# A change to a kernel

A Trainium2 kernel in raw Bass. Each change is traced through the code before it is run; then its result is given, and at the end why.

## The inputs

From the reference program:

~~~python
D_MODEL = 2048
BATCH = 1
SEQ = 128
DEPTH = 2
DEC_BATCH = 1
DEC_SEQ = 128
PAST_LEN = 128
GRID_W = 64
HEAD_DIM = 64
BLK = 128
A_HEADS = 8
A_KV_HEADS = 2
A_GROUP = A_HEADS // A_KV_HEADS
WIN = 128
DIFF_HEADS = 4
DIFF_V_DIM = 2 * HEAD_DIM
NA_HEADS = 8
NA_ROWS = 8
NA_COLS = 16
F_GROUPS = 4
F_GROUP_W = 128
N_BRANCH = 4
BR_W = A_HEADS * HEAD_DIM
IN_W = A_HEADS * HEAD_DIM + 2 * A_KV_HEADS * HEAD_DIM + 2 * DIFF_HEADS * 2 * HEAD_DIM + DIFF_HEADS * DIFF_V_DIM + 3 * NA_HEADS * HEAD_DIM + F_GROUPS * F_GROUP_W
N_GROUPS = 4
EXP_PER_GROUP = 4
N_EXPERTS = N_GROUPS * EXP_PER_GROUP
TOP_K = 2
D_EXPERT = 256
ROPE_BASE = 10000.0
EPS = 1e-6
NEG = -1e30
kernel_name = 'hybrid_diffusion_prefix_trunk_step'
F32 = jnp.float32
_drawn_inputs = setup_inputs
def setup_inputs(seed: int = 0) -> dict:
    key = jax.random.key(seed)
    ks = iter(jax.random.split(key, 40))
    def nrm(shape, scale=1.0):
        return jax.random.normal(next(ks), shape, F32) * scale
    D = D_MODEL
    return {
        'x_prompt': nrm((BATCH, SEQ, D)),
        'x_sample': nrm((DEC_BATCH, DEC_SEQ, D)),
        'cache_attn_k': nrm((DEC_BATCH, DEPTH, PAST_LEN, A_KV_HEADS, HEAD_DIM)),
        'cache_attn_v': nrm((DEC_BATCH, DEPTH, PAST_LEN, A_KV_HEADS, HEAD_DIM)),
        'cache_diff_k': nrm((DEC_BATCH, DEPTH, PAST_LEN, DIFF_HEADS, 2, HEAD_DIM)),
        'cache_diff_v': nrm((DEC_BATCH, DEPTH, PAST_LEN, DIFF_HEADS, DIFF_V_DIM)),
        'cache_na_k': nrm((DEC_BATCH, DEPTH, PAST_LEN, NA_HEADS, HEAD_DIM)),
        'cache_na_v': nrm((DEC_BATCH, DEPTH, PAST_LEN, NA_HEADS, HEAD_DIM)),
        'c': nrm((DEC_BATCH, D)),
        'c_ctx': nrm((D,)),
        'w_mod': nrm((DEPTH, D, 6 * D), D ** -0.5),
        'b_mod': nrm((DEPTH, 6 * D), 0.01),
        'norm1_g': 1.0 + nrm((DEPTH, D), 0.05),
        'w_in': nrm((DEPTH, D, IN_W), D ** -0.5),
        'attn_sink': nrm((DEPTH, A_HEADS)),
        'diff_lambda': nrm((DEPTH, 4, HEAD_DIM), 0.1),
        'diff_sub_g': 1.0 + nrm((DEPTH, DIFF_V_DIM), 0.05),
        'na_rpb': nrm((DEPTH, NA_HEADS, 2 * NA_ROWS - 1, 2 * NA_COLS - 1), 0.1),
        'w_branch': nrm((DEPTH, N_BRANCH, BR_W, D), BR_W ** -0.5),
        'w_gate': nrm((DEPTH, D, N_BRANCH * D), D ** -0.5),
        'b_gate': nrm((DEPTH, N_BRANCH * D), 0.01),
        'w_out': nrm((DEPTH, D, D), D ** -0.5),
        'norm2_g': 1.0 + nrm((DEPTH, D), 0.05),
        'w_router_group': nrm((DEPTH, D, N_GROUPS), D ** -0.5),
        'b_router_group': nrm((DEPTH, N_GROUPS), 0.01),
        'w_router_expert': nrm((DEPTH, D, N_EXPERTS), D ** -0.5),
        'b_router_expert': nrm((DEPTH, N_EXPERTS), 0.01),
        'w_exp_gate': nrm((DEPTH, N_EXPERTS, D, D_EXPERT), D ** -0.5),
        'w_exp_up': nrm((DEPTH, N_EXPERTS, D, D_EXPERT), D ** -0.5),
        'w_exp_down': nrm((DEPTH, N_EXPERTS, D_EXPERT, D), D_EXPERT ** -0.5),
        'final_g': 1.0 + nrm((D,), 0.05),
    }
def setup_inputs(seed=0):
    import zlib
    import numpy as np
    out = dict(_drawn_inputs(seed))
    spreads = {}
    factors = {'b_gate': 3.48,
     'b_router_group': 3.093,
     'attn_sink': 8.0,
     'na_rpb': 2.879,
     'b_router_expert': 3.01}
    for name, (base, spread) in spreads.items():
        noise = np.random.default_rng([zlib.crc32(name.encode()), seed]).standard_normal(out[name].shape)
        drawn = base * np.exp(spread * noise) if base else spread * noise
        out[name] = __import__('jax').numpy.asarray(drawn.astype(out[name].dtype))
    for name, factor in factors.items():
        out[name] = (out[name] * factor).astype(out[name].dtype)
    return out
~~~

## The kernel

This version passes the check below. Parts that the changes do not touch are left out, as marked.

~~~python
import math
from contextlib import ExitStack
import numpy as np
import concourse.bass as bass
from concourse import mybir
F32 = mybir.dt.float32
F32R = mybir.dt.float32r
U32 = mybir.dt.uint32
I32 = mybir.dt.int32
ALU = mybir.AluOpType
ACT = mybir.ActivationFunctionType
AX = mybir.AxisListType
P = 128
TILES = 2
PROMPT, SAMPLE = 0, 1
COLS = 512
KB = 4
# ... lines 18 to 20 left out
HALF = 2
HALVES = KB // HALF
HD = 64
# ... lines 24 to 27 left out
def need(engine, semaphore, count):
    if not (isinstance(count, int) and count <= 0):
        engine.wait_ge(semaphore, count)
class Cursor:
    def __init__(self):
        self.at = {}
        self.loop = None
        self.first = False
    def next(self, name):
        k = self.at.get(name, 0)
        self.at[name] = k + 1
        if self.loop is None:
            return k
        register, first, start, rates = self.loop
        return (register - first) * rates.get(name, 0) + k
    def done(self, name):
        k = self.next(name)
        self.at[name] -= 1
        return k
    def parity(self, name, slots):
        return self.at.get(name, 0) % slots
    def rounds(self, engine, count, body, left_out=None):
# ... lines 50 to 60 left out
        with engine.Fori(1, count) as i:
# ... lines 62 to 68 left out
def shape_constants():
# ... lines 70 to 90 left out
    which = np.tile(np.arange(16, dtype=np.float32), (P, 1))
    group = np.tile(np.arange(16, dtype=np.float32) // 4, (P, 1))
    order = np.stack([t, t + P], 1).astype(np.float32)
    earlier = (t[:, None] < t[None, :]).astype(np.float32)
    places_in_order = np.concatenate([np.tile(np.arange(2 * P, dtype=np.float32), (P, 1)), earlier], 1)
    parts = {"ident": ident, "rope": rope, "fourier": fourier, "mirror": mirror, "mask": mask,
             "which": which, "group": group, "fold": fold, "order": order}
    places, at = {}, 0
# ... lines 99 to 102 left out
def trunk(nc, io, places, sizes):
    D = io["x_prompt"].shape[2]
    DEPTH = io["attn_sink"].shape[0]
    NK = D // P
    NE, DE, IN_W = sizes
    NCH = D // COLS
    MODS = 6 * D // COLS
    UPC = NK // KB
    FIRST = 2 * D // COLS
    def mod_stage(l, stage):
        spans = {"fourier": [(l, MODS - 4, MODS - 3)], "attention": [(l, MODS - 3, MODS)]}
        if l + 1 < DEPTH:
            spans = {"fourier": [(l, MODS - 4, MODS - 2)], "attention": [(l, MODS - 2, MODS), (l + 1, 0, 4)],
                     "norm": [(l + 1, 4, FIRST)]}
# ... lines 117 to 121 left out
    STAGES = ("fourier", "attention", "norm", "turn back")
# ... lines 123 to 135 left out
    with ExitStack() as ctx:
# ... lines 137 to 152 left out
        by_token_t = place("by_token_t", [P, NK, TILES, P], at=spot[0] - 16384)
# ... lines 154 to 182 left out
        full = place("full", [P, 2, COLS], at=full_at)
# ... lines 184 to 193 left out
        mod = place("mod", [P, 2, MODS * 4, 2])
        gains = place("gains", [P, 2 * DEPTH, NK])
        scale_t = place("scale_t", [P, NK, TILES])
# ... lines 197 to 231 left out
        one = constant("which")[:, 1:2]
        fold = const[:, places["fold"][0]:places["fold"][0] + 2]
        banks = [ctx.enter_context(nc.psum_tensor(f"bank{i}", [P, 512], F32)) for i in range(8)]
        turn_banks, mod_bank = banks[5:7], banks[7]
        back_banks = (turn_banks, (banks[4], mod_bank))
        def sem(name):
            return ctx.enter_context(nc.semaphore(name))
        raw_in = [sem(f"raw_in{i}") for i in range(RAW_SLOTS)]
        high_ready, unit_used = sem("high_ready"), sem("unit_used")
        low_ready = [sem(f"low_ready{i}") for i in range(RAW_SLOTS)]
        chunk_read, gate_ready = sem("chunk_read"), sem("gate_ready")
        mod_in = [sem(f"mod_in{i}") for i in range(MOD_SLOTS)]
        dense_in = [sem(f"dense_in{i}") for i in range(2)]
        dense_used, dense_summed, dense_stored = sem("dense_used"), sem("dense_summed"), sem("dense_stored")
        mod_used, mod_copied, mod_turned, mod_stored = sem("mod_used"), sem("mod_copied"), sem("mod_turned"), sem("mod_stored")
        hid_turned, hid_high_ready, hid_stored = sem("hid_turned"), sem("hid_high_ready"), sem("hid_stored")
        start_in, start_turned, cond_sig, cond_ready = sem("start_in"), sem("start_turned"), sem("cond_sig"), sem("cond_ready")
# ... lines 249 to 254 stand in the diff
        lam_sum_ready, lam_exp_ready = sem("lam_sum_ready"), sem("lam_exp_ready")
        hankel_ready = sem("hankel_ready")
        f_first, f_copied, f_second = sem("f_first"), sem("f_copied"), sem("f_second")
        qk_turned, qk_ready = sem("qk_turned"), sem("qk_ready")
        scored, top_ready, exp_ready, weights_ready = sem("scored"), sem("top_ready"), sem("exp_ready"), sem("weights_ready")
        p_turned, p_ready, pv_done, out_high, out_low = sem("p_turned"), sem("p_ready"), sem("pv_done"), sem("out_high"), sem("out_low")
        sub_squares, sub_mean, sub_root, sub_ready, sub_turned = sem("sub_squares"), sem("sub_mean"), sem("sub_root"), sem("sub_ready"), sem("sub_turned")
        row_summed, row_ready = sem("row_summed"), sem("row_ready")
        merged_turned, merged_high, merged_low = sem("merged_turned"), sem("merged_high"), sem("merged_low")
        routed, route_top, route_exp, comb_ready = sem("routed"), sem("route_top"), sem("route_exp"), sem("comb_ready")
        gate_diag_ready, mixer_diag_ready = sem("gate_diag_ready"), sem("mixer_diag_ready")
        final_in, final_scaled, out_stored, cache_stored = sem("final_in"), sem("final_scaled"), sem("out_stored"), sem("cache_stored")
        x_ready = sem("x_ready")
        numbers_in, keys_ready, keys_spread, sort_ready = sem("numbers_in"), sem("keys_ready"), sem("keys_spread"), sem("sort_ready")
        unsort_turned, unsort_ready, comb_sorted = sem("unsort_turned"), sem("unsort_ready"), sem("comb_sorted")
        back_turned, back_copied = sem("back_turned"), sem("back_copied")
        sort_summed, slots_high, slots_low = sem("sort_summed"), sem("slots_high"), sem("slots_low")
        slots_kept = sem("slots_kept")
        windows_ready, window_high, window_low = sem("windows_ready"), sem("window_high"), sem("window_low")
        out_sorted_high, out_back, added = sem("out_sorted_high"), sem("out_back"), sem("added")
# ... lines 275 to 288 left out
        GROUPS = [(j, b, t, g) for j, (b, t) in enumerate(jobs()) for g in range(2)]
        NG = len(GROUPS)
        TURNS = [(n_blocks(b, t) + 3) // 4 for b, t in jobs()]
        def keys(t):
            return 2 if t == SAMPLE else 1
        def score_row(g, r, t):
            return banks[2 * (g % 2) + r % 2], r // 2 * P * keys(t)
        def value_cols(b, head):
            return (head // 4 * HD, HD) if b == "A" else ((head * P, P) if b == "B" else (head * HD, HD))
        V_AT = {"A": AV, "B": BV, "C": CV}
# ... lines 299 to 304 stand in the diff
            at = Cursor()
            def load(src, width=COLS):
                slot = at.parity("unit", RAW_SLOTS)
                at.next("unit")
                need(sp, low_ready[slot], at.next(f"in{slot}") * HALVES)
                sp.dma_start(raw_w[:, slot, :, 0:width], src).then_inc(raw_in[slot], 16)
            def load_mod(l, c):
                for j in range(UPC):
                    slot = at.parity("mod_unit", MOD_SLOTS)
                    need(sp, mod_used, at.next("mod_unit") - MOD_SLOTS + 1)
                    sp.dma_start(mod_w[:, slot, :, :], unit("w_mod", (c + l * MODS) * UPC + j)).then_inc(mod_in[slot], 16)
            def load_dense(slots, c, j):
                slot = at.parity("dense", 2)
                need(sp, dense_used, at.next("dense") - 1)
                sp.dma_start(slots[slot], unit("w_mod", c * UPC + j)).then_inc(dense_in[slot], 16)
            def load_mods(chunks):
                need(sp, unit_used, (at.done("unit") - UPC) * HALVES if chunks else 0)
# ... lines 322 to 345 left out
            for l in range(DEPTH):
# ... lines 347 to 377 left out
                def mixers():
# ... lines 379 to 381 left out
                    for name, a, n in (("new_attn_k", AK, 128), ("new_attn_v", AV, 128), ("new_diff_k", BK, 512),
                                       ("new_diff_v", BV, 512), ("new_na_k", CK, 512), ("new_na_v", CV, 512)):
                        dst = io[name][0, l]
                        dst = dst.rearrange("s h m d -> s (h m d)") if name == "new_diff_k" else dst.rearrange("s h d -> s (h d)")
                        sp.dma_start(dst, proj[:, PROMPT, a:a + n]).then_inc(cache_stored, 16)
# ... lines 387 to 395 left out
                def gates(n):
                    for b in range(4):
# ... lines 398 to 401 left out
                        if b == 0:
# ... lines 403 to 406 left out
                            need(sp, bg_ready, r)
# ... lines 408 to 431 left out
                def routing():
                    sp.dma_start(numbers[:, :], io["numbers"]).then_inc(numbers_in, 16)
                    load_mods(mod_stage(l, "norm") + mod_stage(l, "turn back"))
                def experts(i):
                    for h in range(2):
                        for j in range(UPC):
                            slot = at.parity("unit", RAW_SLOTS)
                            at.next("unit")
                            need(sp, low_ready[slot], at.next(f"in{slot}") * HALVES)
# ... lines 441 to 456 left out
        def _(act):
            at = Cursor()
            def split_high(width=COLS):
# ... lines 460 to 463 left out
                for h in range(HALVES):
                    need(act, unit_used, (u - SPLIT_SLOTS) * HALVES + h + 1)
                    ks = slice(h * HALF, (h + 1) * HALF)
                    act.activation(high_w[:, part, ks, 0:width], raw_w[:, slot, ks, 0:width], ACT.Copy).then_inc(high_ready, 1)
            def split_early(half):
# ... lines 469 to 472 left out
                ks = slice(half * HALF, (half + 1) * HALF)
                act.activation(high_w[:, part, ks, :], raw_w[:, slot, ks, :], ACT.Copy).then_inc(high_ready, 1)
                if half == HALVES - 1:
                    at.next("unit")
                    at.next(f"in{slot}")
            def mods_done():
                act.wait_ge(mod_used, mods_done.units)
            mods_done.units = UPC * FIRST
            def root_mean_square():
                for t in range(TILES):
                    act.activation(normed[:, t, :], x[:, t, :], ACT.Square, accum_out=sum_sq[:, t:t + 1]).then_inc(squares, 1)
# ... lines 484 to 493 stand in the diff
            act.activation(sig[:, 0, 0:2 * NK], mod_bank[:, 0:2 * NK], ACT.Sigmoid).then_inc(cond_sig, 1)
            act.wait_ge(x_ready, 32)
            root_mean_square()
            act.wait_ge(pick_in, 16)
            act.activation(pick[:, :, :], proj[0:36, 0, 0:4 * P].rearrange("p (b n) -> p b n", b=4), ACT.Copy).then_inc(pick_ready, 1)
            for l in range(DEPTH):
# ... lines 500 to 506 stand in the diff
                    for t in range(TILES):
                        dst, src = proj[:, t, bass.ds(col, width)], banks[copy_proj.pair * 2 + t][:, 0:width]
                        if isinstance(col, int) and col == AQ:
                            dst = dst.rearrange("p (h a d) -> p a h d", a=2, d=HD)
                            src = src.rearrange("p (a h d) -> p a h d", a=2, d=HD)
                        copied = act.activation(dst, src, ACT.Copy)
                        if t == 0:
                            continue
                        copied.then_inc(chunk_read, 1)
# ... lines 516 to 537 left out
                def out_copy(first, step, t, source, scale=1.0):
                    n = at.next("out")
                    dst = br_high[:, first:first + step * (source.shape[1] - 1) + 1:step, t, :]
                    act.activation(dst, source, ACT.Copy, scale=scale).then_inc(out_high, 1)
                for t in (SAMPLE, PROMPT):
                    n = at.next("fourier")
                    act.wait_ge(f_first, n + 1)
                    for g in range(2):
                        for part, scale in ((0, 1.0 / P), (1, -1.0 / P)):
                            src = banks[g][:, :].rearrange("p (g c n) -> p g c n", g=2, c=2)[:, :, part, :]
                            dst = e_buf[:, t, g * 512:(g + 1) * 512].rearrange("p (g c n) -> p g c n", g=2, c=2)[:, :, part, :]
                            copied = act.activation(dst, src, ACT.Copy, scale=scale)
# ... lines 550 to 554 left out
                def copy_qk(j):
# ... lines 556 to 558 left out
                    for i in range(TURNS[j]):
                        n = min(4, n_blocks(b, t) - 4 * i)
                        act.wait_ge(qk_turned, at.next("qk") + 1)
                        act.activation(qk_t[:, j % 2, 4 * i:4 * i + n, :],
                                       turn_banks[i % 2][:, 0:n * P].rearrange("p (k n) -> p k n", n=P), ACT.Copy,
                                       scale=HD ** -0.5 if i == 0 else 1.0).then_inc(qk_ready, 1)
                def exps(G):
# ... lines 566 to 572 left out
                    for r in range(4):
                        bank, c = score_row(G, r, t)
                        k = 4 * (G % 2) + r
                        done = act.activation(e_buf[:, G % 2, r * w:(r + 1) * w], bank[:, c:c + w], ACT.Exp,
                                              bias=neg_top[:, k:k + 1], accum_out=esum[:, k:k + 1])
                    done.then_inc(exp_ready, 1)
                def copy_p(G):
# ... lines 580 to 582 left out
                    need(act, pv_done, NG * l + G)
                    for h in range((n + 3) // 4):
                        m = min(4, n - 4 * h)
                        copied = act.activation(p_t[:, 4 * h:4 * h + m, :],
                                                turn_banks[h][:, 0:m * P].rearrange("p (k n) -> p k n", n=P), ACT.Copy)
# ... lines 588 to 592 left out
                for G, (j, b, t, g) in enumerate(GROUPS):
# ... lines 594 to 600 left out
                    elif g == 1:
# ... lines 602 to 610 left out
                        out_copy(4, 1, t, banks[4][:, :].rearrange("p (k n) -> p k n", n=P), scale=sub_g[:, l:l + 1])
# ... lines 612 to 615 left out
                def sigmoids(b, after, done_s, width=COLS):
                    act.wait_ge(unit_used, (at.done("unit") - after) * HALVES)
                    need(act, chunk_read, at.done("chunk") - 1)
# ... lines 619 to 623 left out
                def gates(n):
                    for b in range(4):
                        for j in range(UPC):
                            if b == 0 and j == 2:
                                r = at.next("bg")
                                act.wait_ge(bg_in, r * 32 + 32)
                                need(act, unit_used, (at.done("unit") - 3) * HALVES)
# ... lines 631 to 643 left out
                def mixer_row_copy(i):
                    t, g = i // KB, i % KB
                    act.wait_ge(row_summed, 2 * ROWS * l + i + 1)
                    act.activation(mixer_row[:, t, g * COLS:(g + 1) * COLS], turn_banks[i % 2][:, :], ACT.Copy).then_inc(row_ready, 1)
                def merged_copies():
                    for t in range(TILES):
                        act.wait_ge(merged_turned, at.next("merged") + 1)
                        act.activation(merged_t_high[:, :, t, :], turn_banks[t][:, :].rearrange("p (k n) -> p k n", n=P), ACT.Copy).then_inc(merged_high, 1)
                def w_out_splits():
                    for m in range(NCH):
                        split_high()
                        at.next("chunk")
                at.rounds(act, NCH, gates, W_OUT_SLOTS | {"chunk": NCH, "merged": TILES})
                split_high()
                split_high()
                merged_copies()
                split_high()
                split_high()
                at.at["chunk"] += NCH
# ... lines 663 to 669 stand in the diff
                for i in range(2):
                    copy_back(i)
                act.wait_ge(route_top, 2 * l + 1)
                for t in range(TILES):
                    done = act.activation(route[:, t, 64:68], route[:, t, 0:4], ACT.Exp, bias=route[:, t, 41:42],
                                          accum_out=route[:, t, 42:43])
                done.then_inc(route_exp, 1)
                act.wait_ge(route_top, 2 * l + 2)
                act.activation(route[:, :, 43:44], route[:, :, 43:44], ACT.Exp).then_inc(route_exp, 1)
                for i in range(2, 2 * KB):
                    copy_back(i)
                mods_done.units += UPC * len(mod_stage(l, "norm") + mod_stage(l, "turn back"))
# ... lines 682 to 690 left out
                def unsort_copies():
                    act.wait_ge(unsort_turned, l + 1)
                    for h in range(2):
                        act.activation(unsort[:, 2 * h:2 * h + 2, :, :].rearrange("p g t n -> p (g t n)"), turn_banks[h][:, :], ACT.Copy).then_inc(unsort_ready, 1)
# ... lines 695 to 698 left out
                def gate_values(pair, after):
                    act.wait_ge(unit_used, (at.done("unit") - after) * HALVES)
                    need(act, chunk_read, at.done("chunk") - 1)
# ... lines 702 to 704 left out
                def hid_copy(e):
                    act.wait_ge(hid_turned, at.next("hid") + 1)
                    act.activation(hid_high[:, :, :, :].rearrange("p k t n -> p (k t n)")[:, bass.ds(e * 512, 512)],
                                   turn_banks[hid_copy.bank][:, :], ACT.Copy).then_inc(hid_high_ready, 1)
# ... lines 709 to 749 left out
                def sorted_out(pair, after):
                    n = at.next("sorted_out")
                    act.wait_ge(unit_used, (at.done("unit") - after) * HALVES)
                    need(act, out_back, n)
# ... lines 754 to 772 left out
        def _(dve):
            at = Cursor()
            def split_low(width=COLS, beside=None):
                slot, part = at.parity("unit", RAW_SLOTS), at.parity("unit", SPLIT_SLOTS)
                u = at.next("unit")
                for h in range(HALVES):
                    dve.wait_ge(high_ready, u * HALVES + h + 1)
                    ks = slice(h * HALF, (h + 1) * HALF)
# ... lines 781 to 792 left out
            def dense_product(acc, weights, row, fresh):
                if fresh:
                    return dve.tensor_scalar(acc, weights, row, None, ALU.mult)
                return dve.scalar_tensor_tensor(acc, weights, row, acc, ALU.mult, ALU.add)
            def dense_store(layer, c, chunks, sums):
                dve.wait_ge(dense_summed, at.next("dense_store") + 1)
                own = mod[:, layer, bass.ds(4 * c, 4 * chunks), :]
                dve.tensor_tensor(own, own, sums.rearrange("p (k w) -> p k w", w=2), ALU.add).then_inc(dense_stored, 1)
            def split_early(half):
                slot, part, u = at.parity("unit", RAW_SLOTS), at.parity("unit", SPLIT_SLOTS), at.done("unit")
                dve.wait_ge(high_ready, u * HALVES + half + 1)
                ks = slice(half * HALF, (half + 1) * HALF)
# ... lines 805 to 808 left out
            def mod_copy():
                m = at.next("mod_copy")
                dve.wait_ge(mod_used, m * UPC + UPC)
                need(dve, mod_turned, m)
                dve.tensor_copy(mod_sums[:, :], mod_bank[:, :]).then_inc(mod_copied, 1)
            def mod_store(layer, c):
                m = at.next("mod_store")
                dve.wait_ge(mod_turned, m + 1)
                own = mod[:, layer, bass.ds(c * 4, 4), :]
                dve.tensor_tensor(own, own, mod_bank[:, 0:8].rearrange("p (k w) -> p k w", w=2), ALU.add).then_inc(mod_stored, 1)
# ... lines 819 to 826 left out
            def root_mean_square():
                n = at.next("norm")
                dve.wait_ge(squares, 2 * n + 2)
                dve.tensor_scalar(sum_sq, sum_sq, 1.0 / D, EPS, ALU.mult, ALU.add)
# ... lines 831 to 833 left out
            def norm(l, which, mod_units=0):
                shift, scale, gain = 48 * which, 48 * which + 16, 2 * l + which
                if l or which:
                    root_mean_square()
                dve.drain()
                dve.scalar_tensor_tensor(scale_t[:, :, :], mod[:, l, scale:scale + NK, :], 1.0,
                                         gains[:, gain, :].unsqueeze(2).broadcast_to([P, NK, 2]), ALU.add, ALU.mult)
                def low(i):
                    t, g = i // KB, i % KB
                    dve.wait_ge(norm_high, at.next("norm_low") + 1)
                    dst = slice(g * KB, (g + 1) * KB)
                    dve.tensor_tensor(in_low[:, dst, t, :], full[:, i % 2, :].rearrange("p (k n) -> p k n", n=P),
                                      in_high[:, dst, t, :].bitcast(F32), ALU.subtract).then_inc(norm_low, 1)
                def scaled(t):
                    dve.tensor_scalar(normed[:, t, :], x[:, t, :], rstd[:, t:t + 1], None, ALU.mult).then_inc(normed_ready, 1)
                scaled(0)
# ... lines 850 to 863 stand in the diff
                        low(i - 1)
                    mod_step(mod_units)
                if not which:
                    dve.wait_ge(norm_high, at.done("norm_low") + 1)
                    low(2 * KB - 1)
            dve.wait_ge(cond_sig, 1)
            dve.memset(cond[:, :, :], 0.0)
            dve.drain()
            dve.tensor_copy(mod[:, :, :, :].rearrange("p l k w -> p (l k) w"),
                            mod_bank[:, 32:32 + DEPTH * MODS * 4].unsqueeze(2).broadcast_to([P, DEPTH * MODS * 4, 2]))
            dve.tensor_copy(gains[:, :, :].rearrange("p l k -> p (l k)"), mod_bank[:, 224:224 + 4 * NK])
            dve.tensor_tensor(cond[:, :, 0:2].rearrange("p k w -> p w k"),
                              mod_bank[:, 0:2 * NK].rearrange("p (w k) -> p w k", w=2),
                              sig[:, 0, 0:2 * NK].rearrange("p (w k) -> p w k", w=2), ALU.mult).then_inc(cond_ready, 1)
# ... lines 878 to 884 left out
            for l in range(DEPTH):
                dve.tensor_scalar(sub_g[:, l:l + 1], sub_g[:, l:l + 1], 1.0 - LAM[l], None, ALU.mult)
            for l in range(DEPTH):
                norm(l, 0)
# ... lines 889 to 910 left out
                for a, n in ((AQ, 10), (BQ, 16)):
# ... lines 912 to 916 left out
                    dve.tensor_tensor(u, one, s, ALU.mult)
                    dve.tensor_tensor(v, two, s, ALU.mult)
                    dve.drain()
                    dve.tensor_tensor(one, one, c, ALU.mult)
                    dve.tensor_tensor(two, two, c, ALU.mult)
                    dve.drain()
                    dve.tensor_tensor(one, one, v, ALU.subtract)
                    dve.tensor_tensor(two, two, u, ALU.add).then_inc(roped, 1)
# ... lines 925 to 927 left out
                dve.tensor_tensor(quad[:, :, 0, :], quad[:, :, 0, :], quad[:, :, 1, :], ALU.mult)
                dve.drain()
                dve.tensor_reduce(lam_sum, quad[:, :, 0, :], AX.X, ALU.add).then_inc(lam_sum_ready, 1)
                dve.wait_ge(hankel_in, 64 * (l + 1))
                dve.tensor_tensor(hankel[:, :, :], hankel[:, :, :], mask.unsqueeze(1).broadcast_to([P, C_H, P]), ALU.add).then_inc(hankel_ready, 1)
                def out_rest(first, step, t, source, scale=None):
# ... lines 934 to 936 left out
                    if scale is None:
                        done = dve.tensor_tensor(br_low[:, s, t, :], source, br_high[:, s, t, :].bitcast(F32), ALU.subtract)
                    else:
                        done = dve.scalar_tensor_tensor(br_low[:, s, t, :], source, scale, br_high[:, s, t, :].bitcast(F32),
                                                        ALU.mult, ALU.subtract)
                    done.then_inc(out_low, 1)
                dense_store(l, IN_MODS, DENSE, turn_banks[0][:, 0:8 * DENSE])
# ... lines 944 to 950 left out
                dve.tensor_scalar(lam, lam, LAM[l], None, ALU.add)
                def tops(G):
# ... lines 953 to 965 left out
                    dve.tensor_scalar(neg_top[:, k:k + 4], top[:, k:k + 4], -1.0, None, ALU.mult).then_inc(top_ready, 1)
                def weights(G):
# ... lines 968 to 970 left out
                    if b == "A":
                        dve.tensor_tensor(esum[:, k:k + 4], esum[:, k:k + 4], esink[:, k:k + 4], ALU.add)
# ... lines 973 to 976 left out
                    if b == "B":
                        odd = rsum[:, k + 1:k + 4:2]
                        dve.tensor_scalar(odd, odd, lam, None, ALU.mult)
                        dve.drain()
                        for h in range(2):
                            dve.tensor_scalar(e[:, 2 * h + 1, :], e[:, 2 * h + 1, :], rsum[:, k + 2 * h + 1:k + 2 * h + 2], None, ALU.mult)
                        dve.drain()
                        for h in range(2):
                            done = dve.scalar_tensor_tensor(e[:, 2 * h, :], e[:, 2 * h, :], rsum[:, k + 2 * h:k + 2 * h + 1],
                                                            e[:, 2 * h + 1, :], ALU.mult, ALU.subtract)
                    else:
                        done = dve.tensor_tensor(e, e, rsum[:, k:k + 4].unsqueeze(2).broadcast_to([P, 4, w]), ALU.mult)
# ... lines 989 to 992 left out
                for G, (j, b, t, g) in enumerate(GROUPS):
# ... lines 994 to 1001 left out
                    elif g == 1:
                        n = at.next("sub")
                        dve.wait_ge(sub_squares, n + 1)
                        dve.tensor_scalar(sub_sq, sub_sq, 1.0 / P, EPS, ALU.mult, ALU.add)
# ... lines 1006 to 1008 left out
                        dve.tensor_tensor(p_t[:, 0:B_H, :],
                                          banks[4][:, :].rearrange("p (h n) -> p h n", n=P),
                                          sub_rstd.unsqueeze(2).broadcast_to([P, B_H, P]), ALU.mult).then_inc(sub_ready, 1)
                        out_rest(4, 1, t, banks[4][:, :].rearrange("p (k n) -> p k n", n=P), scale=sub_g[:, l:l + 1])
                    mod_step(0)
                def merge(pair, b, n, after):
# ... lines 1015 to 1017 left out
                    if b == 0:
                        need(dve, merged_turned, at.done("merged"))
                    dve.wait_ge(unit_used, (at.done("unit") - after) * HALVES)
                    cols = bass.ds(n * COLS, COLS)
                    for t in range(TILES):
                        dst = merged[:, t, :] if b == 0 else prod[:, t, :]
                        done = dve.tensor_tensor(dst, banks[2 * pair + t][:, :], sig[:, t, :], ALU.mult)
                    if b:
                        dve.drain()
                        done = dve.tensor_tensor(merged[:, :, :], merged[:, :, :], prod[:, :, :], ALU.add)
# ... lines 1028 to 1031 left out
                def add_to_x(m, after):
# ... lines 1033 to 1037 left out
                    for t in range(TILES):
                        dve.tensor_tensor(prod[:, t, :], banks[2 * pair + t][:, :], mixer_row[:, t, cols], ALU.mult)
                    dve.drain()
                    dve.tensor_tensor(x[:, :, cols], x[:, :, cols], prod[:, :, :], ALU.add).then_inc(chunk_read, 1)
                def merged_rest():
                    for t in range(TILES):
                        dve.wait_ge(merged_high, at.next("merged") + 1)
                        dve.tensor_tensor(merged_t_low[:, :, t, :], turn_banks[t][:, :].rearrange("p (k n) -> p k n", n=P),
# ... lines 1046 to 1110 left out
                norm(l, 1, len(mod_stage(l, "norm")) * UPC // (2 * KB))
                dve.wait_ge(routed, l + 1)
                logits = banks[4][:, 0:64].rearrange("p (t n) -> p t n", t=2)
                for a, n, c in ((0, 4, 0), (8, 16, 4)):
                    dve.tensor_tensor(route[:, :, a:a + n], logits[:, :, c:c + n],
                                      router_b[:, l, c:c + n].unsqueeze(1).broadcast_to([P, 2, n]), ALU.add)
# ... lines 1117 to 1126 left out
                dve.tensor_scalar(route[:, :, 41:42], picked[:, :, 0:1], -1.0, None, ALU.mult).then_inc(route_top, 1)
                dve.drain()
                groups_of = ranks[:, 0:18].rearrange("p (t n) -> p t n", t=2)
                for t in range(TILES):
                    dve.tensor_scalar(groups_of[:, t, 0:4], constant("which")[:, 0:4], route[:, t, 40:41], None, ALU.is_equal)
                    done = dve.tensor_scalar(groups_of[:, t, 4:9], constant("which")[:, 0:5], route[:, t, 40:41], None, ALU.is_gt)
                done.then_inc(keys_ready, 1)
                mod_step(0)
                for t in range(TILES):
                    dve.tensor_scalar(route[:, t, 24:40], constant("group"), route[:, t, 40:41], None, ALU.is_equal)
                dve.drain()
                dve.tensor_scalar(route[:, :, 48:64], route[:, :, 24:40], 1e30, -1e30, ALU.mult, ALU.add)
                dve.tensor_tensor(route[:, :, 24:40], route[:, :, 24:40], route[:, :, 8:24], ALU.mult)
                dve.drain()
                dve.tensor_tensor(route[:, :, 24:40], route[:, :, 24:40], route[:, :, 48:64], ALU.add)
# ... lines 1142 to 1155 left out
                dve.tensor_tensor(place_in, before, ends[:, 0:4].unsqueeze(1).broadcast_to([P, TILES, GROUP_N]), ALU.add)
                dve.tensor_tensor(count, ends[:, 1:5], ends[:, 0:4], ALU.subtract)
                dve.drain()
                dve.tensor_tensor(same, place_in, groups_of[:, :, 0:4], ALU.mult)
                dve.tensor_scalar(one_window, count, float(P), None, ALU.is_le)
                dve.drain()
                dve.tensor_reduce(rank, same, AX.X, ALU.add)
                dve.scalar_tensor_tensor(first, ends[:, 0:4], float(P), one_window, ALU.min, ALU.mult)
# ... lines 1164 to 1174 left out
                dve.tensor_scalar(route[:, :, 46:47], route[:, :, 43:44], 1.0, None, ALU.add)
# ... lines 1176 to 1179 left out
                dve.tensor_tensor(route[:, :, 46:47], route[:, :, 46:47], route[:, :, 47:48], ALU.mult)
                dve.drain()
                dve.tensor_tensor(route[:, :, 47:48], route[:, :, 46:47], route[:, :, 43:44], ALU.mult)
                dve.drain()
                for t in range(TILES):
                    dve.tensor_scalar(comb[:, t, :], constant("which"), route[:, t, 44:45], route[:, t, 46:47], ALU.is_equal, ALU.mult)
                    dve.tensor_scalar(route[:, t, 48:64], constant("which"), route[:, t, 45:46], route[:, t, 47:48], ALU.is_equal, ALU.mult)
                dve.drain()
                dve.tensor_tensor(comb[:, :, :], comb[:, :, :], route[:, :, 48:64], ALU.add).then_inc(comb_ready, 1)
# ... lines 1189 to 1205 left out
                def hidden(pair, e):
                    n = at.next("hidden")
                    dve.wait_ge(gate_ready, n + 1)
                    need(dve, hid_turned, n)
                    for t in range(TILES):
                        done = dve.scalar_tensor_tensor(prod[:, t, DE:2 * DE], banks[2 * pair + t][:, DE:2 * DE], comb[:, t, bass.ds(e, 1)],
                                                        sig[:, t, 0:DE], ALU.mult, ALU.mult)
                    done.then_inc(chunk_read, 1)
                def hid_rest(e, bank):
                    dve.wait_ge(hid_high_ready, at.next("hid") + 1)
                    cols = bass.ds(e * 512, 512)
                    dve.tensor_tensor(hid_low[:, :, :, :].rearrange("p k t n -> p (k t n)")[:, cols], turn_banks[bank][:, :],
# ... lines 1218 to 1255 left out
                def sorted_rest(pair):
                    n = at.next("sorted_rest")
                    dve.wait_ge(out_sorted_high, n + 1)
                    need(dve, out_back, n)
# ... lines 1260 to 1262 left out
                def add_back(n, out):
# ... lines 1264 to 1266 left out
                    for t in range(TILES):
                        dve.tensor_tensor(prod[:, t, :], out[t][:, :], gate_row[:, t, cols], ALU.mult)
                    dve.drain()
                    dve.tensor_tensor(x[:, :, cols], x[:, :, cols], prod[:, :, :], ALU.add).then_inc(added, 1)
# ... lines 1271 to 1292 left out
            for t in range(TILES):
                dve.scalar_tensor_tensor(x[:, t, :], x[:, t, :], rstd[:, t:t + 1], final_gain[:, :], ALU.mult, ALU.mult).then_inc(final_scaled, 1)
        @block.tensor
        def _(pe):
            at = Cursor()
            def chunk(highs, lows, first_block, blocks, width=COLS, bias=None):
                pair = at.parity("chunk", 2)
                need(pe, chunk_read, at.next("chunk") - 1)
                for j in range(blocks // KB):
# ... lines 1302 to 1304 left out
                    for k in range(KB):
                        if k % HALF == 0:
                            pe.wait_ge(low_ready[slot], u * HALVES + k // HALF + 1)
                        kk = first_block + j * KB + k
                        for t in range(TILES):
# ... lines 1310 to 1312 left out
                            pe.matmul(out, highs[:, kk, t, :], high_w[:, part, k, 0:width], start=start, stop=False)
                            pe.matmul(out, highs[:, kk, t, :], low_w[:, part, k, 0:width], start=False, stop=False)
                            done = pe.matmul(out, lows[:, kk, t, :], high_w[:, part, k, 0:width], start=False, stop=stop)
                        if k % HALF == HALF - 1:
                            done.then_inc(unit_used, 1)
                    if j == 2 and bias is not None:
                        bias(pair)
            def mod_units(units):
                for _ in range(units):
                    slot, j = at.parity("mod_unit", MOD_SLOTS), at.parity("mod_unit", UPC)
                    at.next("mod_unit")
                    if j == 0:
                        need(pe, mod_stored, at.next("mod_chunk"))
# ... lines 1326 to 1341 left out
            def dense_sums(out, acc, chunks, count):
                need(pe, dense_stored, at.next("dense_sum") - 1)
# ... lines 1344 to 1351 left out
                return pe.transpose(bank[:, col:col + width], src, ident[0:src.shape[0], 0:src.shape[0]])
            def route_logits(i):
                t, g = i // KB, i % KB
                for k in range(g * KB, (g + 1) * KB):
                    done = pe.matmul(banks[4][:, t * 32:t * 32 + 20], by_token_t[:, k, t, :], router_raw[:, k, :], start=k == 0, stop=k == NK - 1)
                return done
            def norm(mods=0, routes=False):
                for i in range(2 * KB):
                    t, g = i // KB, i % KB
# ... lines 1361 to 1367 stand in the diff
                    mod_step(mods)
# ... lines 1369 to 1377 stand in the diff
            for l in range(DEPTH):
                turn(mod_bank, 32 + l * MODS * 4, normed[0:MODS * 4, 0, (1 + l) * P:(2 + l) * P], MODS * 4)
            turn(mod_bank, 224, normed[0:4 * NK, 0, 3 * P:4 * P], 4 * NK).then_inc(start_turned, 1)
            pe.wait_ge(cond_ready, 1)
            def mod_start(c):
                mod_units(UPC)
                mod_turn()
            at.rounds(pe, FIRST, mod_start)
            pe.wait_ge(pick_ready, 1)
            for l in range(DEPTH):
                norm()
                pe.wait_ge(norm_low, 2 * KB * (l + 1))
# ... lines 1390 to 1394 left out
                dense_sums(turn_banks[0], in_mod_acc, range(DENSE), DENSE_LAYER * l + DENSE_IN)
                at.at["dense_done"] = DENSE_LAYER * l + DENSE_IN
                pe.wait_ge(chunk_read, LAYER_CHUNKS * l + IN_CHUNKS + 1)
                for t in (SAMPLE, PROMPT):
                    n = at.next("fourier")
                    need(pe, f_copied, n)
# ... lines 1401 to 1406 left out
                    need(pe, out_low, at.next("out"))
# ... lines 1408 to 1410 left out
                def turn_qk(j):
# ... lines 1412 to 1420 left out
                    if t == SAMPLE:
# ... lines 1422 to 1425 left out
                        elif b == "B":
# ... lines 1427 to 1431 left out
                    for i in range(TURNS[j]):
                        need(pe, qk_ready, at.next("qk") - (i > 0))
                        for k, src in enumerate(srcs[4 * i:4 * i + 4]):
                            done = turn(turn_banks[i % 2], k * P, src)
# ... lines 1436 to 1452 left out
                def turn_weights(G):
# ... lines 1454 to 1456 left out
                    need(pe, p_ready, NG * l + G)
# ... lines 1458 to 1460 left out
                    for r in rows:
                        for i in range(keys(t)):
                            c = r * w + i * P
                            done = turn(turn_banks[n // 4], n % 4 * P, e_buf[:, G % 2, c:c + P])
                            n += 1
                    done.then_inc(p_turned, 1)
                def values(G):
# ... lines 1468 to 1471 left out
                    if not (b == "B" and g == 1):
                        need(pe, out_low, at.next("out"))
# ... lines 1474 to 1516 left out
                def mixer_row_product(i):
                    pe.wait_ge(mixer_diag_ready, ROWS * l + i + 1)
                    need(pe, row_ready, 2 * ROWS * l + i - 1)
                    pe.matmul(turn_banks[i % 2][:, :], ones[:, :], diag[:, i % 2, :], start=True, stop=True).then_inc(row_summed, 1)
                def turn_merged():
                    pe.wait_ge(row_ready, 2 * ROWS * l + ROWS)
                    for t in range(TILES):
                        at.next("merged")
                        for k in range(KB):
                            done = turn(turn_banks[t], k * P, merged[:, t, k * P:(k + 1) * P])
# ... lines 1527 to 1531 left out
                def gates(n):
                    for b in range(4):
                        chunk(in_high, in_low, 0, NK, bias=lambda pair: gate_bias(pair, b))
# ... lines 1535 to 1557 left out
                norm(len(mod_stage(l, "norm")) * UPC // (2 * KB), routes=True)
                mod_step(0)
                def turn_back(i):
                    t, g = i % 2, i // 2
                    need(pe, back_copied, 2 * KB * l + i - 1)
                    for k in range(KB):
                        done = turn(banks[i % 2], k * P, by_token_t[:, g * KB + k, t, :])
# ... lines 1565 to 1586 left out
                for q in range(NK // 2):
                    need(pe, slots_low, NK // 2 * l + q - 1)
                    for k in range(2):
                        for t in range(TILES):
                            kk = 2 * q + k
                            done = pe.matmul(banks[2 + q % 2][:, k * 2 * P:(k + 1) * 2 * P], by_token[:, t, kk * P:(kk + 1) * P], sort[:, t, :],
# ... lines 1593 to 1596 left out
                def sort_outputs():
# ... lines 1598 to 1605 left out
                    for g in range(GROUP_N):
                        for t in range(TILES):
                            turn(turn_banks[g // 2], (g % 2 * TILES + t) * P, sort_windows[:, t, g, :])
# ... lines 1609 to 1625 left out
                def hid_turn(bank, half):
                    n = at.next("hid")
                    pe.wait_ge(chunk_read, at.done("chunk") - half)
                    need(pe, hid_stored, n - 1)
                    for k in range(2):
                        for t in range(TILES):
                            done = turn(turn_banks[bank], (k * 2 + t) * P, prod[:, t, DE + k * P:DE + (k + 1) * P])
                    done.then_inc(hid_turned, 1)
                def expert_chunk(turned_bank, piece, row, windows):
                    pair = at.parity("chunk", 2)
                    need(pe, chunk_read, at.next("chunk") - 1)
                    for j in range(UPC):
# ... lines 1638 to 1648 left out
                        for k in range(KB):
                            if k % HALF == 0:
                                pe.wait_ge(low_ready[slot], u * HALVES + k // HALF + 1)
                            kk = j * KB + k
                            high, low = high_w[:, part, k, :], low_w[:, part, k, :]
                            out = banks[2 * pair][:, :]
                            pe.matmul(out, win_high[:, kk, :], high, start=kk == 0, stop=False)
                            pe.matmul(out, win_high[:, kk, :], low, start=False, stop=False)
                            done = pe.matmul(out, win_low[:, kk, :], high, start=False, stop=kk == NK - 1)
                            if 1 in windows:
                                out, rest = banks[2 * pair + 1][:, :], by_slot[:, kk, P:2 * P]
                                pe.matmul(out, rest, high.bitcast(F32), start=kk == 0, stop=False)
                                done = pe.matmul(out, rest, low.bitcast(F32), start=False, stop=kk == NK - 1)
# ... lines 1662 to 1680 left out
                def down_units(pair, g, windows):
                    for unit in (2 * g, 2 * g + 1):
# ... lines 1683 to 1685 left out
                        for k in range(KB):
                            if k % HALF == 0:
                                pe.wait_ge(low_ready[slot], u * HALVES + k // HALF + 1)
                            kk = unit * KB + k
# ... lines 1690 to 1743 left out
def kernel(**inputs):
# ... lines 1745 to 1777 left out
    io = {n: nc.dram_tensor("in_" + n, a.shape, F32, kind="ExternalInput").ap() for n, a in arrays.items()}
    io |= {n: nc.dram_tensor("out_" + n, s, F32, kind="ExternalOutput").ap() for n, s in outs.items()}
# ... lines 1780 to 1782 left out
~~~

## The check

Each version is built for the chip and then run in the instruction-level simulator with its race detector on. The run must end, and the outputs must be finite and agree with the reference within bounds. A version can fail by a data race, a semaphore race, a deadlock, NaN or inf, wrong values, a read of memory that it has not written, or a refusal by the build. The simulator fills memory that was never written with NaN and refuses most reads of bytes that still belong to an earlier tile.

## Change 1, to the kernel above

~~~diff
--- before.py
+++ after.py
@@ -249,6 +249,7 @@
         pick_in, pick_ready, vectors_in = sem("pick_in"), sem("pick_ready"), sem("vectors_in")
         bg_in, bg_clear, bg_high, bg_ready = sem("bg_in"), sem("bg_clear"), sem("bg_high"), sem("bg_ready")
         squares, mean_ready, root_ready, normed_ready = sem("squares"), sem("mean_ready"), sem("root_ready"), sem("normed_ready")
+        norm_odd = sem("norm_odd")
         norm_turned, norm_full, norm_high, norm_low = sem("norm_turned"), sem("norm_full"), sem("norm_high"), sem("norm_low")
         roped = sem("roped")
         cache_a_in, cache_bc_in, hankel_in, lam_in_s, router_in = sem("cache_a_in"), sem("cache_bc_in"), sem("hankel_in"), sem("lam_in_s"), sem("router_in")
@@ -299,6 +300,9 @@
         BRANCH = {"A": 0, "B": 1, "C": 2, "F": 3}
         def unit(name, i):
             return io[name][bass.ds(i, 1)].rearrange("a p (k n) -> p (a k) n", k=KB)
+        def wait_full(engine, group):
+            if group >= 0:
+                engine.wait_ge(norm_odd if group % 2 else norm_full, group // 2 + 1)
         block = ctx.enter_context(nc.Block())
         @block.sync
         def _(sp):
@@ -484,10 +488,26 @@
                     act.drain()
                 act.wait_ge(mean_ready, at.next("norm") + 1)
                 act.activation(rstd, rstd, ACT.Sqrt).then_inc(root_ready, 1)
-            def norm():
+            def norm_group(l, which, i):
+                t, g = i // KB, i % KB
+                n = at.next("norm_group")
+                if i % 2:
+                    act.wait_ge(norm_turned, n + 1)
+                    if not which:
+                        need(act, norm_low, 2 * KB * l + i - 1)
+                    for k in range(KB):
+                        kk = g * KB + k
+                        dst = by_token_t[:, kk, t, :] if which else full[:, 1, k * P:(k + 1) * P]
+                        done = act.activation(dst, turn_banks[1][:, k * P:(k + 1) * P], ACT.Identity,
+                                              scale=scale_t[:, kk, t:t + 1], bias=mod[:, l, 48 * which + kk, t:t + 1])
+                    done.then_inc(norm_odd, 1)
+                    act.drain()
+                elif not which:
+                    wait_full(act, n)
+            def norm(l):
                 for i in range(2 * KB):
                     t, g = i // KB, i % KB
-                    act.wait_ge(norm_full, at.next("norm_group") + 1)
+                    norm_group(l, 0, i)
                     act.activation(in_high[:, g * KB:(g + 1) * KB, t, :],
                                    full[:, i % 2, :].rearrange("p (k n) -> p k n", n=P), ACT.Copy).then_inc(norm_high, 1)
             act.wait_ge(start_turned, 1)
@@ -500,7 +520,7 @@
                 if l:
                     act.wait_ge(added, NCH * l)
                     root_mean_square()
-                norm()
+                norm(l)
                 def copy_proj(col, width, after):
                     at.next("chunk")
                     act.wait_ge(unit_used, (at.done("unit") - after) * HALVES)
@@ -663,7 +683,8 @@
                 at.at["row"] = 2 * ROWS * l + ROWS
                 act.wait_ge(chunk_read, at.done("chunk"))
                 root_mean_square()
-                at.at["norm_group"] += 2 * KB
+                for i in range(2 * KB):
+                    norm_group(l, 1, i)
                 def copy_back(i):
                     act.wait_ge(back_turned, at.next("back_turned") + 1)
                     act.activation(by_token[:, i % 2, i // 2 * COLS:(i // 2 + 1) * COLS], banks[i % 2][:, :], ACT.Copy).then_inc(back_copied, 1)
@@ -850,14 +871,15 @@
                 for i in range(2 * KB):
                     t, g = i // KB, i % KB
                     n = at.next("norm_group")
-                    dve.wait_ge(norm_turned, n + 1)
-                    dve.drain()
-                    for k in range(KB):
-                        kk = g * KB + k
-                        dst = by_token_t[:, kk, t, :] if which else full[:, i % 2, k * P:(k + 1) * P]
-                        done = dve.tensor_scalar(dst, turn_banks[i % 2][:, k * P:(k + 1) * P],
-                                                 scale_t[:, kk, t:t + 1], mod[:, l, shift + kk, t:t + 1], ALU.mult, ALU.add)
-                    done.then_inc(norm_full, 1)
+                    if i % 2 == 0:
+                        dve.wait_ge(norm_turned, n + 1)
+                        dve.drain()
+                        for k in range(KB):
+                            kk = g * KB + k
+                            dst = by_token_t[:, kk, t, :] if which else full[:, 0, k * P:(k + 1) * P]
+                            done = dve.tensor_scalar(dst, turn_banks[0][:, k * P:(k + 1) * P],
+                                                     scale_t[:, kk, t:t + 1], mod[:, l, shift + kk, t:t + 1], ALU.mult, ALU.add)
+                        done.then_inc(norm_full, 1)
                     if i == 0:
                         scaled(1)
                     elif not which:
@@ -1361,7 +1383,7 @@
                     n = at.next("norm_group")
                     if g == 0:
                         pe.wait_ge(normed_ready, at.next("norm") + 1)
-                    need(pe, norm_full, n - 1)
+                    wait_full(pe, n - 2)
                     for k in range(KB):
                         done = turn(turn_banks[i % 2], k * P, normed[:, t, (g * KB + k) * P:(g * KB + k + 1) * P])
                     done.then_inc(norm_turned, 1)
@@ -1369,9 +1391,9 @@
                     if routes and i >= 2:
                         route_logits(i - 2)
                 if routes:
-                    pe.wait_ge(norm_full, at.done("norm_group") - 1)
+                    wait_full(pe, at.done("norm_group") - 2)
                     route_logits(2 * KB - 2)
-                    pe.wait_ge(norm_full, at.done("norm_group"))
+                    wait_full(pe, at.done("norm_group") - 1)
                     route_logits(2 * KB - 1).then_inc(routed, 1)
             pe.wait_ge(start_in, 16 * (3 + DEPTH + 2 * DEPTH))
             turn(mod_bank, 0, normed[0:2 * NK, 0, 0:P], 2 * NK)
~~~

### Trace

1. The diff, hunk by hunk.
 - A new semaphore `norm_odd`.
 - A helper `wait_full(engine, group)`, which picks `norm_odd` or `norm_full` by parity and waits for `group // 2 + 1`.
 - ScalarE gains `norm_group(l, which, i)`: odd groups read `turn_banks[1]` (bank 6), `scale_t` and `mod`, and write `full[:, 1]` or `by_token_t`. `norm` becomes `norm(l)`.
 - The ScalarE call site passes `l`.
 - The ScalarE cursor bump `+= 2 * KB` becomes eight `norm_group(l, 1, i)` calls.
 - VectorE handles only even groups: bank 5, `full[:, 0]`, `norm_full`.
 - TensorE waits go through `wait_full`, before the turns and before `route_logits`.

2. Do the counts agree? Each norm has 2*KB = 8 groups, so the parity of n equals the parity of i. After even group m `norm_full` is m/2+1, and after odd group m `norm_odd` is (m-1)/2+1. TensorE at n=0 and n=1 gets a negative group and no wait. At n=2 it waits `norm_full` 1, at n=3 `norm_odd` 1, at n=7 `norm_odd` 3 (group 5), and at n=8 `norm_odd` is untouched while group 6 gives `norm_full` 4. The old `need(pe, norm_full, n - 1)` meant groups through n-2; the last user of the same bank is exactly n-2. Equal protection per bank.

3. Router logits: at i, `route_logits(i - 2)` reads the four `by_token_t` blocks of group i-2, whose producer was just waited for. After the second norm of layer 0 the cursor is 16: `wait_full(pe, 14)` is `norm_full` 8, and `wait_full(pe, 15)` is `norm_odd` 8. Both are totals reached by 16 groups. Later `turn_back` reads of `by_token_t` come behind these on TensorE.

4. Is `scale_t` written before ScalarE reads it? VectorE issues the `scale_t` write, then `scaled(0)` with `normed_ready`. TensorE waits `normed_ready` at g == 0, turns, and increments `norm_turned`; ScalarE waits `norm_turned` n+1. The Trainium skill states VectorE is a strict FIFO queue, but is its completion enough? The passing `exps` signals only its last activation for four, and `merge`-style code signals the last product, so an increment on a later instruction already publishes earlier ones here. The `mod` shift columns (0 to 15, or 48 to 63) were stored by VectorE earlier still, and the same chain covers them.

5. Can `scale_t` be overwritten under a ScalarE read? The next norm writes it after VectorE's `root_mean_square`, which waits `squares` 2n+2. ScalarE issues those squares after all its `norm_group` activations, so the reads have gone before. For `mod`, the stores during `norm(l, 1)` are within layer l+1 chunks 4 to 7; ScalarE reads within layer l columns 48 to 63. Disjoint bytes.

6. `full[:, 1]`, first norm, l=0. i=1: ScalarE waits `norm_turned` 2; `need(norm_low, 0)` is skipped, and nothing in this norm used the slot. i=3: waits `norm_low` 2, which `low(1)` sets. i=7: waits `norm_low` 6, set by `low(5)`. With l=1, i=1 it waits 8, all of the previous layer. ScalarE's own reading of slot 1 into `in_high` is covered by the same `norm_low` wait, since `low` first waits the `norm_high` that this reading increments. Its read-after-write within a group has `act.drain()` between. The low half on VectorE waits `norm_high`, which follows that read. Closed.

7. `full[:, 0]`: VectorE at i=2 writes after `low(0)`, issued at i=1, which waited `norm_high` 1, so ScalarE had read slot 0. The drain in group 2 remains. Odd trips lost `dve.drain()`: does `low(0)` at i=1 now read bytes group 0 has not finished? `low(0)` waits `norm_high` 1; ScalarE produced that after `wait_full(act, 0)`, hence after group 0's increment. A semaphore covers it. At i=6, group 6 is read by `low(6)` at i=7, with the same chain.

8. Other work beside the lost drain: `scaled(1)` reads `rstd` and writes `normed[:, 1]`, with an unchanged drain at group 0 ahead of it. The `mod_copy` and `mod_store` lines shown carry their own semaphore waits; the body of `mod_step` is left out. Group 0 still drains before the first VectorE use of `scale_t`.

9. Does memory shared with `full` or `by_token_t` lose an ordering by changing writer? The placement lines are left out. ScalarE writes after `norm_turned`, which carries everything VectorE finished before `scaled(0)` and everything TensorE issued up to those turns. VectorE's former write waited on the same semaphore, and between it and `scaled(0)` the printed lines have no unrelated wait in the first norm. Nothing printed opens a gap.

10. Bank traffic: while ScalarE reads bank 6, TensorE turns into bank 5 and VectorE reads bank 5 under its own wait. TensorE re-enters bank 6 only behind `norm_odd`. After the first norm `pe.wait_ge(norm_low, 2 * KB * (l + 1))` implies `low(7)`, thus `norm_high` of group 7, thus the bank 6 read. After the second norm `wait_full` of the last group closes it. No collision.

11. Deadlock, first norm: ScalarE in_high(0) needs VectorE group 0; `low(0)` needs in_high(0); ScalarE group 1 needs only turn 1; VectorE `low(1)` at i=2 needs in_high(1); ScalarE group 3 needs `low(1)` and turn 3, which needs `norm_odd` 1. Always backwards. `low(7)` at the end needs in_high(7), which needs `low(5)`, issued at i=6. No cycle.

12. Deadlock, second norm: ScalarE now stays in the groups before `copy_back`, but `back_turned` comes from TensorE after its norm, and `route_top` after `routed`. `mod_step` on VectorE waits `mod_used` and `mod_turned` from TensorE, not ScalarE. VectorE on odd trips is only less blocked. No cycle.

13. Operand legality: Identity with a `[P, 1]` scale and `[P, 1]` bias from SBUF, source PSUM, destination SBUF. The Trainium skill's ScalarE page gives `func(scale * in + bias)` with either as a per-partition pointer, and cheap filler functions such as identity in every table set. The result is one fused rounding instead of two operations, a tiny difference. One more semaphore stays under the 256 on the core, of which some are reserved, by the names printed.

14. Semaphore ownership: `norm_odd` is incremented by ScalarE alone, `norm_full` by VectorE alone, and no clears. ScalarE's cursor goes 0 to 8 in `norm(l)` and 8 to 16 in the second norm, as the old bump did.

15. Forecast: no fault is found. The riskiest new access is ScalarE's write of `full[:, 1]` against VectorE's low-half read, closed by `need(act, norm_low, 2 * KB * l + i - 1)`; next is the dropped drain, closed by the `norm_high` wait in `low`. Residual doubt rests on left-out placement and `mod_step` lines.

Verdict before the run: it passes the check (chance of passing: 88 in 100).

### Result

The version passed the check.

## Why change 1 passed

A near version failed with a data race:

~~~text
PsumBankConflict: PSUM bank conflict (core 0): DVE READ(bank5) and the earlier Activation READ(bank5) both use PSUM bank 5, partitions 0-31, and nothing orders them: the earlier instruction is Activation instruction #7 and engine DVE is only synchronized with Activation instructions through #5.
Prior Instruction I-1883 : ACT Activation out=[dt.float32@full_83_set+384:[[1024, 128], [1, 128]]] in=[dt.float32@bank5_set+384:[[512, 128], [1, 128]], dt.float32@mod_94_set+6:[[384, 128], [1, 1]], dt.float32@scale_t_96_set+6:[[32, 128], [1, 1]], 0] func=ActivationFunctionType.Identity  update:S[norm_shared]++1
[cut]
~~~

From that version to this one (the hunks that bear on the fault; 4 others are left out):

~~~diff
--- before.py
+++ after.py
@@ -486,23 +489,24 @@
                 act.wait_ge(mean_ready, at.next("norm") + 1)
                 act.activation(rstd, rstd, ACT.Sqrt).then_inc(root_ready, 1)
-            def norm_share(l, which, i):
+            def norm_group(l, which, i):
                 t, g = i // KB, i % KB
                 n = at.next("norm_group")
-                act.wait_ge(norm_turned, n + 1)
-                if not which:
-                    need(act, norm_low, at.next("norm_share") - 1)
-                for k in range(HALF, KB):
-                    kk = g * KB + k
-                    dst = by_token_t[:, kk, t, :] if which else full[:, i % 2, k * P:(k + 1) * P]
-                    done = act.activation(dst, turn_banks[i % 2][:, k * P:(k + 1) * P], ACT.Identity,
-                                          scale=scale_t[:, kk, t:t + 1], bias=mod[:, l, 48 * which + kk, t:t + 1])
-                done.then_inc(norm_shared, 1)
-                return n
+                if i % 2:
+                    act.wait_ge(norm_turned, n + 1)
+                    if not which:
+                        need(act, norm_low, 2 * KB * l + i - 1)
+                    for k in range(KB):
+                        kk = g * KB + k
+                        dst = by_token_t[:, kk, t, :] if which else full[:, 1, k * P:(k + 1) * P]
+                        done = act.activation(dst, turn_banks[1][:, k * P:(k + 1) * P], ACT.Identity,
+                                              scale=scale_t[:, kk, t:t + 1], bias=mod[:, l, 48 * which + kk, t:t + 1])
+                    done.then_inc(norm_odd, 1)
+                    act.drain()
+                elif not which:
+                    wait_full(act, n)
             def norm(l):
                 for i in range(2 * KB):
                     t, g = i // KB, i % KB
-                    n = norm_share(l, 0, i)
-                    act.drain()
-                    act.wait_ge(norm_full, n + 1)
+                    norm_group(l, 0, i)
                     act.activation(in_high[:, g * KB:(g + 1) * KB, t, :],
                                    full[:, i % 2, :].rearrange("p (k n) -> p k n", n=P), ACT.Copy).then_inc(norm_high, 1)
@@ -868,12 +872,13 @@
                     t, g = i // KB, i % KB
                     n = at.next("norm_group")
-                    dve.wait_ge(norm_turned, n + 1)
-                    dve.drain()
-                    for k in range(HALF):
-                        kk = g * KB + k
-                        dst = by_token_t[:, kk, t, :] if which else full[:, i % 2, k * P:(k + 1) * P]
-                        done = dve.tensor_scalar(dst, turn_banks[i % 2][:, k * P:(k + 1) * P],
-                                                 scale_t[:, kk, t:t + 1], mod[:, l, shift + kk, t:t + 1], ALU.mult, ALU.add)
-                    done.then_inc(norm_full, 1)
+                    if i % 2 == 0:
+                        dve.wait_ge(norm_turned, n + 1)
+                        dve.drain()
+                        for k in range(KB):
+                            kk = g * KB + k
+                            dst = by_token_t[:, kk, t, :] if which else full[:, 0, k * P:(k + 1) * P]
+                            done = dve.tensor_scalar(dst, turn_banks[0][:, k * P:(k + 1) * P],
+                                                     scale_t[:, kk, t:t + 1], mod[:, l, shift + kk, t:t + 1], ALU.mult, ALU.add)
+                        done.then_inc(norm_full, 1)
                     if i == 0:
                         scaled(1)
@@ -1379,6 +1384,5 @@
                     if g == 0:
                         pe.wait_ge(normed_ready, at.next("norm") + 1)
-                    need(pe, norm_full, n - 1)
-                    need(pe, norm_shared, n - 1)
+                    wait_full(pe, n - 2)
                     for k in range(KB):
                         done = turn(turn_banks[i % 2], k * P, normed[:, t, (g * KB + k) * P:(g * KB + k + 1) * P])
~~~

The change could most easily break on a turn bank that two engines read with nothing between them. The message states the rule: two engines' reads of one PSUM bank and partitions must be ordered. The Trainium skill agrees for the chip, reads against reads included.

In the near version both engines read `turn_banks[i % 2]` in every group: VectorE took `range(HALF)`, ScalarE took `range(HALF, KB)`, and neither waited for the other's read of that group before its own: ahead of its read VectorE waited on `norm_turned`, and ScalarE on `norm_turned` and, in the first norm, on `norm_low` of earlier groups; its `act.wait_ge(norm_full, n + 1)` came only after its reads. The printed ScalarE read starts at `bank5_set+384`, which is k = 3, updates `norm_shared`, and meets a DVE read of bank 5. The DVE instruction is not printed; likely it is the `tensor_scalar` half of a norm group.

Here `if i % 2 == 0:` leaves bank 5 to VectorE, and `if i % 2:` gives bank 6 to ScalarE, so within a norm group each bank has one reader. TensorE re-enters a bank only after `wait_full(pe, n - 2)`, the group that last used it: n = 2 waits `norm_full` 1, n = 3 waits `norm_odd` 1. After the last groups, `norm_low` of 8 per layer in the first norm, and `wait_full(pe, at.done("norm_group") - 1)` in the second, cover bank 6 before TensorE goes on.

The trace in hindsight. Step 10 decided it: one reader per bank, TensorE back only behind the matching semaphore. It looked at TensorE against the readers and said little of reader against reader, the near version's fault; the split by parity in steps 1 and 2 covers that.

Step 4 argues that a later increment "already publishes earlier ones here" from the code's habit. It also misses a second chain in the first norm: there ScalarE's `wait_full(act, n)` for group 0 comes before its group 1, and `norm_full` is incremented behind VectorE's `dve.drain()`. In the second norm ScalarE skips that wait, group 0's `dve.drain()` does not gate ScalarE's group 1, and the `scale_t` chain rests on VectorE's order. Step 5 omits `norm(l, 0)`, where ScalarE reads `mod` shift columns 4 to 7 and 12 to 15. Steps 8, 9 and 12 rest on left-out `mod_step` and placement lines, and step 12 states the waits of `mod_step` as fact. The pass settles these for the simulator's check; the chip was not run.

To carry over. When work on a PSUM bank is divided between VectorE and ScalarE, check that no two of their accesses, reads included, meet in one bank and quadrant unordered. Dividing by bank keeps them apart; dividing one bank's columns does not.
